# One-hot construction split between the scalar and vector engines, with activation and G stores moved to the scalar queue and the one-hot phase stretched over two U steps per round

A Trainium2 kernel in raw Bass, reviewed for correctness before it was run.

## The reference

~~~python
import jax, jax.numpy as jnp
from jax import lax
import numpy as np
D_MODEL = 1024
BATCH = 1
SEQ = 512
DEPTH = 1
CONV_WIDTH = D_MODEL
CONV_TAPS = 3
POOL_WIDTH = D_MODEL
POOL_WINDOWS = (2, 4, 8, 16)
N_POOL_GROUPS = len(POOL_WINDOWS)
POOL_GROUP = POOL_WIDTH // N_POOL_GROUPS
N_BRANCHES = 2
IN_COLS = 3 * CONV_WIDTH + POOL_WIDTH + N_BRANCHES * D_MODEL
PEER_HEADS = 8
N_KEYS = 128
N_EXPERTS = N_KEYS * N_KEYS
PEER_TOPK = 16
QUERY_DIM = 256
HALF_QUERY = QUERY_DIM // 2
TOKEN_CHUNK = 128
EPS = 1e-6
kernel_name = "hybrid_shortconv_pool_peer_block"
def rmsnorm(x, g):
    xf = x.astype(jnp.float32)
    y = xf * lax.rsqrt(jnp.mean(xf * xf, axis=-1, keepdims=True) + EPS)
    return (y * g.astype(jnp.float32)).astype(x.dtype)
def causal_short_conv(z, w):
    s = z.shape[1]
    zp = jnp.pad(z, ((0, 0), (CONV_TAPS - 1, 0), (0, 0)))
    y = w[0] * zp[:, 0:s]
    for k in range(1, CONV_TAPS):
        y = y + w[k] * zp[:, k:k + s]
    return y
def multiscale_causal_pool(p, w_grp, scale):
    b, s, _ = p.shape
    pf = p.astype(jnp.float32).reshape(b, s, N_POOL_GROUPS, POOL_GROUP)
    cs = jnp.cumsum(pf, axis=1)
    pos = jnp.arange(s)
    outs = []
    for g, win in enumerate(POOL_WINDOWS):
        c = cs[:, :, g]
        lag = jnp.pad(c, ((0, 0), (win, 0), (0, 0)))[:, :s]
        cnt = jnp.minimum(pos + 1, win).astype(jnp.float32)[None, :, None]
        outs.append((c - lag) / cnt - pf[:, :, g])
    pooled = jnp.stack(outs, axis=2).astype(p.dtype)
    mixed = jnp.einsum('bsgc,gcd->bsgd', pooled, w_grp)
    return mixed.reshape(b, s, POOL_WIDTH) * scale
def hybrid_mixer(xn, w_in, conv_w, w_conv_out, pool_w, pool_scale, w_pool_out, w_out):
    proj = xn @ w_in
    c0, c1, c2 = CONV_WIDTH, 2 * CONV_WIDTH, 3 * CONV_WIDTH
    c3 = c2 + POOL_WIDTH
    b_gate = proj[..., :c0]
    c_gate = proj[..., c0:c1]
    h = proj[..., c1:c2]
    p = proj[..., c2:c3]
    g_a = proj[..., c3:c3 + D_MODEL]
    g_b = proj[..., c3 + D_MODEL:]
    y_a = (b_gate * causal_short_conv(c_gate * h, conv_w)) @ w_conv_out
    y_b = multiscale_causal_pool(p, pool_w, pool_scale) @ w_pool_out
    merged = jax.nn.sigmoid(g_a) * y_a + jax.nn.sigmoid(g_b) * y_b
    return merged @ w_out
def peer(xn, w_query, sub_keys, expert_u, expert_v):
    b, s, d = xn.shape
    t = b * s
    xf = xn.reshape(t, d)
    q = (xf @ w_query).reshape(t, PEER_HEADS, 2, HALF_QUERY)
    scores = jnp.einsum('thpk,hpnk->thpn', q, sub_keys).astype(jnp.float32)
    v1, i1 = lax.top_k(scores[:, :, 0], PEER_TOPK)
    v2, i2 = lax.top_k(scores[:, :, 1], PEER_TOPK)
    cand = (v1[..., :, None] + v2[..., None, :]).reshape(t, PEER_HEADS, PEER_TOPK * PEER_TOPK)
    best, pos = lax.top_k(cand, PEER_TOPK)
    e1 = jnp.take_along_axis(i1, pos // PEER_TOPK, axis=-1)
    e2 = jnp.take_along_axis(i2, pos % PEER_TOPK, axis=-1)
    experts = (e1 * N_KEYS + e2).reshape(t, PEER_HEADS * PEER_TOPK)
    gates = jax.nn.softmax(best, axis=-1).reshape(t, PEER_HEADS * PEER_TOPK).astype(xn.dtype)
    def chunk_fn(args):
        xc, ic, gc = args
        u = expert_u[ic]
        a = jax.nn.gelu(jnp.einsum('cd,ced->ce', xc, u), approximate=False) * gc
        v = expert_v[ic]
        return jnp.einsum('ce,ced->cd', a, v)
    n_chunks = t // TOKEN_CHUNK
    out = lax.map(chunk_fn, (xf.reshape(n_chunks, TOKEN_CHUNK, d),
                             experts.reshape(n_chunks, TOKEN_CHUNK, -1),
                             gates.reshape(n_chunks, TOKEN_CHUNK, -1)))
    return out.reshape(b, s, d)
def setup_inputs(seed: int = 0) -> dict:
    key = jax.random.key(seed)
    ks = jax.random.split(key, 18)
    f32 = jnp.float32
    L, D = DEPTH, D_MODEL
    nrm = lambda k, shape, sc: (jax.random.normal(k, shape, f32) * sc)
    return {
        "x": jax.random.normal(ks[0], (BATCH, SEQ, D), f32),
        "norm_mix_g": 1.0 + nrm(ks[1], (L, D), 0.02),
        "w_in": nrm(ks[2], (L, D, IN_COLS), D ** -0.5),
        "conv_w": nrm(ks[3], (L, CONV_TAPS, CONV_WIDTH), CONV_TAPS ** -0.5),
        "w_conv_out": nrm(ks[4], (L, CONV_WIDTH, D), CONV_WIDTH ** -0.5),
        "pool_w": nrm(ks[5], (L, N_POOL_GROUPS, POOL_GROUP, POOL_GROUP), POOL_GROUP ** -0.5),
        "pool_scale": 1.0 + nrm(ks[6], (L, POOL_WIDTH), 0.02),
        "w_pool_out": nrm(ks[7], (L, POOL_WIDTH, D), POOL_WIDTH ** -0.5),
        "w_out": nrm(ks[8], (L, D, D), D ** -0.5),
        "norm_ffn_g": 1.0 + nrm(ks[9], (L, D), 0.02),
        "w_query": nrm(ks[10], (L, D, PEER_HEADS * QUERY_DIM), D ** -0.5),
        "sub_keys": nrm(ks[11], (L, PEER_HEADS, 2, N_KEYS, HALF_QUERY), HALF_QUERY ** -0.5),
        "expert_u": nrm(ks[12], (L, N_EXPERTS, D), D ** -0.5),
        "expert_v": nrm(ks[13], (L, N_EXPERTS, D), 0.5),
        "norm_final_g": 1.0 + nrm(ks[14], (D,), 0.02),
    }
def reference(x, norm_mix_g, w_in, conv_w, w_conv_out, pool_w, pool_scale, w_pool_out,
              w_out, norm_ffn_g, w_query, sub_keys, expert_u, expert_v, norm_final_g):
    h = x
    for l in range(DEPTH):
        xn = rmsnorm(h, norm_mix_g[l])
        h = h + hybrid_mixer(xn, w_in[l], conv_w[l], w_conv_out[l], pool_w[l],
                             pool_scale[l], w_pool_out[l], w_out[l])
        xn = rmsnorm(h, norm_ffn_g[l])
        h = h + peer(xn, w_query[l], sub_keys[l], expert_u[l], expert_v[l])
    return rmsnorm(h, norm_final_g)
_drawn_inputs = setup_inputs
def setup_inputs(seed=0):
    import zlib
    import numpy as np
    out = dict(_drawn_inputs(seed))
    spreads = {}
    factors = {}
    for name, (base, spread) in spreads.items():
        noise = np.random.default_rng([zlib.crc32(name.encode()), seed]).standard_normal(out[name].shape)
        drawn = base * np.exp(spread * noise) if base else spread * noise
        out[name] = __import__('jax').numpy.asarray(drawn.astype(out[name].dtype))
    for name, factor in factors.items():
        out[name] = (out[name] * factor).astype(out[name].dtype)
    return out
~~~

## The kernel before

This version passed the check below.

Parts that the change does not touch are left out, as marked.

~~~python
from contextlib import ExitStack
import numpy as np
import concourse.bass as bass
import concourse.mybir as mybir
F32, F32R, U32 = mybir.dt.float32, mybir.dt.float32r, mybir.dt.uint32
ALU, ACT, AX = mybir.AluOpType, mybir.ActivationFunctionType, mybir.AxisListType
P = 128
T = 512
D = 1024
NB = D // P
TAPS = 3
WINDOWS = (2, 4, 8, 16)
PAD = max(WINDOWS)
HEADS = 8
TOPK = 16
KEYS = 128
HALVES = 2 * HEADS
CHUNKS = T // P
UNITS = CHUNKS * HEADS
EPS = 1e-6
SLOTS = 4
LOWEST = -3.4028234663852886e38
N_IN, N_POOL = 4 * NB, len(WINDOWS)
AT_POOL = N_IN
AT_GATE = AT_POOL + N_POOL
AT_OUT = AT_GATE + 4 * NB
AT_QUERY = AT_OUT + NB
AT_U = AT_QUERY + HALVES
AT_V = AT_U + KEYS
N_TILES = AT_V + KEYS
GT = P
DT = T - GT
DENSE = slice(GT, T)
PAIRS = HEADS * TOPK
ROW_SLOTS = 4
TOPK_STEPS = UNITS // 2 - 3
ONEHOT_AT = TOPK_STEPS + 2
TOKENS_PER_STEP = 64
ONEHOT_STEPS = DT // TOKENS_PER_STEP
PLAIN_AT = ONEHOT_AT + ONEHOT_STEPS
U_STEPS = KEYS // SLOTS
TOKENS_PER_GROUP = 4
GROUPS_PER_STEP = TOKENS_PER_STEP // TOKENS_PER_GROUP
ROWS_ONEHOT = 2 * 8
ROWS_PLAIN = ROWS_ONEHOT + ONEHOT_STEPS * 4
PIECE = 32
N_PIECES = DT // PIECE
USES_GATE = NB
USES_OUT = USES_GATE + NB
USES_QUERY = USES_OUT + NB // SLOTS
USES_U = USES_QUERY + HALVES // SLOTS
USES_V = USES_U + U_STEPS
COL_G_MIX, COL_G_FFN, COL_G_FIN, COL_SCALE, COL_CONV = 0, 8, 16, 24, 32
COL_INV = COL_CONV + TAPS * NB
N_PARAMS = COL_INV + PAD
def ds(i, n=1):
    return bass.ds(i, n)
class MemoryMap:
    def __init__(self, nc, at):
        self.nc, self.at = nc, at
    def __call__(self, name, shape, dtype=F32):
        size = 4 * int(np.prod(shape[1:]))
        tensor = self.nc.alloc_sbuf_tensor_at(name, shape, dtype, offset=self.at)
        self.at += (size + 31) // 32 * 32
        return tensor
class Chain:
    def __init__(self, engine, sem):
        self.engine, self.sem, self.count, self.base = engine, sem, 0, 0
    def enter(self, i, per_pass):
        self.start, self.per_pass, self.count = self.base + self.count, per_pass, 0
        self.base = i * per_pass + self.start
    def leave(self, passes):
        assert self.count == self.per_pass, (self.count, self.per_pass)
        self.base, self.count = self.start + passes * self.per_pass, 0
    def did(self, instruction):
        instruction.then_inc(self.sem, 1)
        self.count += 1
    def wait(self):
        self.engine.wait_ge(self.sem, self.base + self.count)
    def hold(self, carrier):
        self.wait()
        self.engine.sem_inc(carrier, 1)
def build(nc, x_t, params_d, w_in_d, pool_d, gate_d, w_out_d, query_d, keys_d, u_d, v_d, u_rows, out_d,
          act_dram, g_dram):
    ctx = ExitStack()
    with ctx:
# ... lines 87 to 155 left out
        g_sb = g_build("g_sb", [P, 2, KEYS, PIECE])
        assert g_build.at <= peer.at
        v_part = MemoryMap(nc, fixed.at)
        act_in = v_part("act_in", [P, SLOTS, DT])
        g_in = v_part("g_in", [P, N_PIECES, SLOTS, PIECE])
        a_f = v_part("a_f", [P, 2, DT])
        a_hi = v_part("a_hi", [P, SLOTS, DT], F32R)
        a_lo = v_part("a_lo", [P, SLOTS, DT], F32R)
        assert v_part.at <= peer.at
        out_sb = MemoryMap(nc, fixed.at)("out_sb", [P, NB, T])
        bank = [ctx.enter_context(nc.psum_tensor(f"bank{b}", [P, T], F32)) for b in range(8)]
        def sem(name):
            return ctx.enter_context(nc.semaphore(name))
# ... lines 169 to 179 left out
        h_ready = sem("h_ready")
        xn_f = sem("xn_f")
        xn_h = sem("xn_h")
        xn_l = sem("xn_l")
        c_copied, p_copied = sem("c_copied"), sem("p_copied")
        uf_ready, uh_ready, ul_ready = sem("uf_ready"), sem("uh_ready"), sem("ul_ready")
        pf_ready, ph_ready, pl_ready = sem("pf_ready"), sem("ph_ready"), sem("pl_ready")
        mf_ready, mh_ready, ml_ready = sem("mf_ready"), sem("mh_ready"), sem("ml_ready")
        sigmoids = sem("sigmoids")
        gf_ready, gh_ready, gl_ready = sem("gf_ready"), sem("gh_ready"), sem("gl_ready")
        q_ready, scored, scores_ready = sem("q_ready"), sem("scored"), sem("scores_ready")
        act_ready = sem("act_ready")
        act_stored = [sem(f"act_stored{b}") for b in range(SLOTS)]
        shifted, exp_ready, gates_ready = sem("shifted"), sem("exp_ready"), sem("gates_ready")
        turned, turned_copied = sem("turned"), sem("turned_copied")
        onehots_ready, onehots_used = sem("onehots_ready"), sem("onehots_used")
        g_copied = sem("g_copied")
        g_stored = [sem(f"g_stored{k}") for k in range(2)]
        act_loaded = [sem(f"act_loaded{b}") for b in range(SLOTS)]
        g_loaded = sem("g_loaded")
        af_ready, ah_ready, al_ready = sem("af_ready"), sem("ah_ready"), sem("al_ready")
        acc_done = sem("acc_done")
        h2_ready, out_ready, out_stored = sem("h2_ready"), sem("out_ready"), sem("out_stored")
        ident_ready = sem("ident_ready")
        x_turned, x_tok_ready = sem("x_turned"), sem("x_tok_ready")
        rows_loaded = [sem(f"rows_loaded{k}") for k in range(ROW_SLOTS)]
        wait_carried = sem("wait_carried")
        rows_used = sem("rows_used")
        dots_gelu = sem("dots_gelu")
        tok_done = sem("tok_done")
        var_ready, root_ready = sem("var_ready"), sem("root_ready")
# ... lines 211 to 214 left out
        def _(sp):
            def load_raw(source, k, n, slot):
                if not isinstance(n, int) or n >= SLOTS:
                    sp.wait_ge(lo_done, n - SLOTS + 1)
                sp.dma_start(w_raw[:, slot, :], source[ds(k), :, :].rearrange("o p d -> (o p) d")
                             ).then_inc(raw_loaded[slot], 16)
            def load_all(source, first, count, start=0):
                with sp.Fori(start // SLOTS, count // SLOTS) as i:
                    for b in range(SLOTS):
                        load_raw(source, SLOTS * i + b, SLOTS * i + (first + b), b)
            for half in range(2):
                sp.dma_start(h_t[:, 4 * half:4 * half + 4, :], x_t[:, 4 * half:4 * half + 4, :]
# ... lines 227 to 240 left out
            for k in range(2):
                sp.wait_ge(g_stored[k], 16 * N_PIECES // 2)
            def load_v_group(g):
                for b in range(SLOTS):
                    load_raw(v_d, SLOTS * g + b, SLOTS * g + (AT_V + b), b)
                    if not isinstance(g, int):
                        sp.wait_ge(af_ready, SLOTS * g + (b - SLOTS + 1))
                    sp.wait_ge(act_stored[b], 16 * g + 16)
                    sp.dma_start(act_in[:, b, :], act_dram[ds(SLOTS * g + b), :, :].rearrange("o p t -> (o p) t")
                                 ).then_inc(act_loaded[b], 16)
                    if b == 0:
                        if not isinstance(g, int):
                            sp.wait_ge(af_ready, SLOTS * g)
                        sp.dma_start(g_in[:], g_dram[:, :, ds(SLOTS * g, SLOTS), :]).then_inc(g_loaded, 16)
            load_v_group(0)
            with sp.Fori(1, KEYS // SLOTS) as g:
                load_v_group(g)
            for j in range(NB):
# ... lines 259 to 262 left out
        def _(pool):
            pool.memset(ones[:], 1.0).then_inc(consts, 1)
            pool.memset(z_pad[:, 0:TAPS - 1], 0.0).then_inc(consts, 1)
            pool.memset(p_pad[:, 0:PAD], 0.0).then_inc(consts, 1)
            pool.memset(ident[:], 0.0).then_inc(consts, 1)
            pool.iota(iota_rank[:], pattern=[[1, TOPK]], base=0, channel_multiplier=0).then_inc(consts, 1)
            pool.iota(iota_key[:], pattern=[[1, KEYS]], base=0, channel_multiplier=0,
                      allow_small_or_imprecise_dtypes=True).then_inc(consts, 1)
            pool.wait_ge(consts, 6)
            pool.affine_select(out=ident[:], in_=ident[:], compare_op=ALU.not_equal, fill=1.0, base=0,
                               pattern=[[-1, P]], channel_multiplier=1).then_inc(consts, 1)
            def gather(table, r, slot):
                pool.wait_ge(rows_used, r + 1)
                pool.sem_inc(wait_carried, 1)
                pool.indirect_dma_start(out=rows[:, slot, :], out_offset=None,
                                        in_=table.rearrange("a p d -> (a p) d"),
                                        in_offset=bass.IndirectOffsetOnAxis(ap=row_index[:, slot:slot + 1], axis=0)
                                        ).then_inc(rows_loaded[slot], 16)
            def store_activations(step, gathers=0, at=0):
                for b in range(SLOTS):
                    for k in range(gathers * b, gathers * (b + 1)):
                        gather(u_rows, at + k, k % ROW_SLOTS)
                    pool.wait_ge(act_ready, SLOTS * step + (b + 1))
                    pool.dma_start(act_dram[ds(SLOTS * step + b), :, :].rearrange("o p t -> (o p) t"),
                                   act_out[:, b, :]).then_inc(act_stored[b], 16)
            with pool.Fori(0, TOPK_STEPS) as step:
                store_activations(step)
            with pool.Fori(0, 2) as s:
                store_activations(s + TOPK_STEPS, 2, 8 * s)
            with pool.Fori(0, ONEHOT_STEPS) as s:
                store_activations(s + ONEHOT_AT, 1, 4 * s + ROWS_ONEHOT)
                for k in range(2):
                    pool.wait_ge(g_copied, GROUPS_PER_STEP * s + (SLOTS + GROUPS_PER_STEP // 2 * (k + 1)))
                    pool.dma_start(g_dram[:, ds(2 * s + k), :, :].rearrange("p o e t -> p (o e) t"),
                                   g_sb[:, k, :, :]).then_inc(g_stored[k], 16)
            with pool.Fori(0, U_STEPS - PLAIN_AT) as s:
                store_activations(s + PLAIN_AT, 2, 8 * s + ROWS_PLAIN)
            with pool.Fori(0, PAIRS // ROW_SLOTS) as g:
                for slot in range(ROW_SLOTS):
                    gather(v_d, ROW_SLOTS * g + (PAIRS + slot), slot)
        @block.scalar
        def _(act):
            def root(count):
                act.wait_ge(var_ready, count)
                act.activation(scratch[:, 0, :], row_stat[:], ACT.Sqrt).then_inc(root_ready, 1)
            def split_weight(n, slot, times):
                act.wait_ge(raw_loaded[slot], 16 * times)
                if not isinstance(n, int) or n >= SLOTS:
                    act.wait_ge(job_done, n - SLOTS + 1)
                act.activation(w_hi[:, slot, :], w_raw[:, slot, :], ACT.Copy).then_inc(hi_done, 1)
            def norm_hi(base):
                for j in range(NB):
                    act.wait_ge(xn_f, base + j + 1)
                    act.activation(xn_hi[:, j, :], scratch[:, j % 2, :], ACT.Copy).then_inc(xn_h, 1)
            for j in range(NB):
                if j % 4 == 0:
                    act.wait_ge(x_loaded[j // 4], 16)
                if j >= 2:
                    act.wait_ge(summed, j - 1)
                act.activation(scratch[:, j % 2, :], h_t[:, j, :], ACT.Square).then_inc(squared, 1)
            split_weight(0, 0, 1)
            root(1)
# ... lines 325 to 327 left out
            split_weight(3, 3, 1)
            with act.Fori(0, NB) as i:
                act.wait_ge(job_done, SLOTS * i + 1)
                act.activation(p_pad[:, PAD:], bank[0][:], ACT.Copy).then_inc(p_copied, 1)
# ... lines 332 to 335 left out
                act.wait_ge(pf_ready, i + 1)
                act.activation(mix_hi[:, ds(i), :], pool_f[:], ACT.Copy).then_inc(ph_ready, 1)
                split_weight(SLOTS * i + 6, 2, i + 2)
                split_weight(SLOTS * i + 7, 3, i + 2)
                act.wait_ge(uf_ready, i + 1)
                act.activation(u_hi[:, ds(i), :], u_f[:], ACT.Copy).then_inc(uh_ready, 1)
            for g in range(N_POOL):
                act.wait_ge(job_done, AT_POOL + g + 1)
# ... lines 344 to 351 left out
                split_weight(AT_GATE + g, g, NB + 2)
            with act.Fori(0, NB) as i:
                for b, sig in ((0, sig_a), (1, sig_b)):
                    act.wait_ge(job_done, SLOTS * i + (AT_GATE + b + 1))
# ... lines 356 to 359 left out
                act.wait_ge(gf_ready, i + 1)
                act.activation(merged_hi[:, ds(i), :], scratch[:, 0, :], ACT.Copy).then_inc(gh_ready, 1)
            with act.Fori(0, NB // SLOTS) as i:
                for b in range(SLOTS):
                    split_weight(SLOTS * i + (AT_OUT + SLOTS + b), b, i + (2 * NB + 3))
                    act.wait_ge(h_ready, SLOTS * i + (b + 1))
                    act.activation(scratch[:, b % 2, :], h_t[:, ds(SLOTS * i + b), :], ACT.Square).then_inc(squared, 1)
            root(2)
            norm_hi(NB)
            with act.Fori(0, HALVES // SLOTS) as i:
                def copy_scores(b):
                    act.wait_ge(scored, SLOTS * i + (b + 1))
                    act.activation(scores[:, :, ds(SLOTS * i + b), :].rearrange("p c o n -> p c (o n)"),
                                   bank[4 + b][:].rearrange("p (c n) -> p c n", c=CHUNKS),
                                   ACT.Copy).then_inc(scores_ready, 1)
                for b in range(SLOTS):
                    act.wait_ge(job_done, SLOTS * i + (AT_QUERY + b + 1))
                    act.activation(q_sb[:, b, :], bank[b][:], ACT.Copy).then_inc(q_ready, 1)
                    split_weight(SLOTS * i + (AT_QUERY + SLOTS + b), b, i + (AT_QUERY // SLOTS + 2))
                    if b >= 1:
                        copy_scores(b - 1)
                copy_scores(SLOTS - 1)
            for k in range(2):
                act.wait_ge(x_turned, k + 1)
                act.activation(x_tok[:, k * T:(k + 1) * T], bank[4 + k][:], ACT.Copy).then_inc(x_tok_ready, 1)
            def gelu_tile(step, b):
                act.wait_ge(job_done, SLOTS * step + (AT_U + b + 1))
                if not isinstance(step, int) or step > 0:
                    act.wait_ge(act_stored[b], 16 * step)
                act.activation(act_out[:, b, :], bank[b][:, DENSE], ACT.Gelu).then_inc(act_ready, 1)
                split_weight(SLOTS * step + (AT_U + SLOTS + b), b, step + (AT_U // SLOTS + 2))
            def copy_g(s, q):
                if q % 8 == 0 and not isinstance(s, int):
                    act.wait_ge(g_stored[q // 8], 16 * s)
                act.wait_ge(onehots_used, GROUPS_PER_STEP * s + (SLOTS + q + 1))
                t = TOKENS_PER_GROUP * (q % 8)
                act.activation(g_sb[:, q // 8, :, t:t + TOKENS_PER_GROUP].rearrange("p e t -> p t e"),
                               bank[4 + q % SLOTS][:].rearrange("p (t e) -> p t e", e=KEYS),
                               ACT.Copy).then_inc(g_copied, 1)
            def g_step(s):
                for b in range(SLOTS):
                    gelu_tile(s + ONEHOT_AT, b)
                    for q in range(4 * b, 4 * b + 4):
                        copy_g(s, q)
            for b in range(SLOTS):
                gelu_tile(0, b)
            with act.Fori(1, TOPK_STEPS + 1) as step:
                for b in range(SLOTS):
                    gelu_tile(step, b)
            act.wait_ge(shifted, 1)
            act.activation(best[:], best[:], ACT.Exp).then_inc(exp_ready, 1)
            for b in range(SLOTS):
                gelu_tile(TOPK_STEPS + 1, b)
            for k, turned_to in enumerate((e1_t, e2_t, gate_t)):
                act.wait_ge(turned, k + 1)
                act.activation(turned_to[:], bank[4 + k][:, 0:DT], ACT.Copy).then_inc(turned_copied, 1)
            act.sem_inc(g_copied, SLOTS)
            g_step(0)
            with act.Fori(1, ONEHOT_STEPS) as s:
                g_step(s)
            with act.Fori(PLAIN_AT, U_STEPS - 1) as step:
                for b in range(SLOTS):
                    gelu_tile(step, b)
            def split_a(m, b):
                act.wait_ge(af_ready, m + 1)
                act.activation(a_hi[:, b, :], a_f[:, b % 2, :], ACT.Copy).then_inc(ah_ready, 1)
            for b in range(SLOTS):
                gelu_tile(U_STEPS - 1, b)
                split_a(b, b)
            act.wait_ge(rows_used, ROW_SLOTS + PAIRS)
            act.activation(dots[:], dots[:], ACT.Gelu).then_inc(dots_gelu, 1)
            with act.Fori(1, KEYS // SLOTS) as g:
                for b in range(SLOTS):
                    split_weight(SLOTS * g + (AT_V + b), b, g + (AT_V // SLOTS + 1))
                    split_a(SLOTS * g + b, b)
            for j in range(NB):
                act.wait_ge(h2_ready, j + 1)
                if j >= 2:
                    act.wait_ge(summed, NB + 1 + j - 1)
                act.activation(scratch[:, j % 2, :], h_t[:, j, :], ACT.Square).then_inc(squared, 1)
            root(3)
        @block.tensor
        def _(pe):
            def k_block(tensor, slot, k):
                return tensor[:, slot, k * P:(k + 1) * P]
            def tile_product(n, b, uses, act_hi, act_lo, parts=None, base=0, tokens=slice(0, T)):
                pe.wait_ge(lo_done, n + 1)
                pe.wait_ge(bank_free[b], uses)
                for k in range(NB):
                    if parts is not None:
                        pe.wait_ge(parts, base + k + 1)
                    hi, lo = k_block(w_hi, b, k), k_block(w_lo, b, k)
                    out = bank[b][:, tokens]
                    pe.matmul(out, hi, act_hi[:, k, tokens], start=k == 0, stop=False)
                    pe.matmul(out, hi, act_lo[:, k, tokens], start=False, stop=False)
                    last = pe.matmul(out, lo, act_hi[:, k, tokens], start=False, stop=k == NB - 1)
                last.then_inc(job_done, 1)
            pe.wait_ge(consts, 7)
            for j in range(NB):
# ... lines 459 to 465 left out
            for g in range(N_POOL):
# ... lines 467 to 469 left out
                for jo in range(2):
                    to = bank[4 + 2 * (g % 2) + jo]
                    for ki in range(2):
# ... lines 473 to 476 left out
                        last = pe.matmul(to[:], lo, x_hi, start=False, stop=ki == 1)
                last.then_inc(job_done, 1)
            with pe.Fori(0, NB) as i:
                for b, (a_h, a_l) in enumerate(((xn_hi, xn_lo), (xn_hi, xn_lo), (u_hi, u_lo), (mix_hi, mix_lo))):
# ... lines 481 to 488 left out
            pe.wait_ge(h_ready, NB + 1)
            pe.matmul(bank[4][:], ones[:], row_stat[:], start=True, stop=True).then_inc(summed, 1)
            pe.wait_ge(keys_loaded, 16)
            with pe.Fori(0, HALVES // SLOTS) as i:
                def score(b):
                    pe.wait_ge(q_ready, SLOTS * i + (b + 1))
                    for c in range(CHUNKS):
                        last = pe.matmul(bank[4 + b][:, c * KEYS:(c + 1) * KEYS], q_sb[:, b, c * P:(c + 1) * P],
                                         keys_t[:, ds(SLOTS * i + b), :].rearrange("p o n -> p (o n)"),
                                         start=True, stop=True)
                    last.then_inc(scored, 1)
                for b in range(SLOTS):
                    tile_product(SLOTS * i + (AT_QUERY + b), b, i + (USES_QUERY + 1), xn_hi, xn_lo,
                                 xn_l if b == 0 else None, NB)
                    if b >= 1:
                        score(b - 1)
# ... lines 505 to 507 left out
            for k in range(2):
                for j in range(4 * k, 4 * k + 4):
                    at = bank[4 + k][:, (j - 4 * k) * P:(j - 4 * k + 1) * P]
                    pe.matmul(at, xn_hi[:, j, 0:GT], ident_r[:], start=True, stop=False)
                    last = pe.matmul(at, xn_lo[:, j, 0:GT], ident_r[:], start=False, stop=True)
                last.then_inc(x_turned, 1)
            def u_tile(step, b):
                tile_product(SLOTS * step + (AT_U + b), b, step + (USES_U + 1), xn_hi, xn_lo, tokens=DENSE)
            with pe.Fori(0, ONEHOT_AT) as step:
                for b in range(SLOTS):
                    u_tile(step, b)
            pe.wait_ge(x_tok_ready, 2)
            pe.wait_ge(gates_ready, 1)
            for k, tensor in enumerate((e1, e2, best)):
                for c in range(1, CHUNKS):
                    last = pe.transpose(bank[4 + k][:, (c - 1) * P:c * P],
                                        tensor[:, c, :, :].rearrange("p h r -> p (h r)"), ident[:])
                last.then_inc(turned, 1)
            pe.sem_inc(onehots_used, SLOTS)
            with pe.Fori(0, ONEHOT_STEPS) as s:
                for b in range(SLOTS):
                    u_tile(s + ONEHOT_AT, b)
                    for q in range(4 * b, 4 * b + 4):
                        pe.wait_ge(onehots_ready, GROUPS_PER_STEP * s + (q + 1))
                        pe.wait_ge(g_copied, GROUPS_PER_STEP * s + (q + 1))
                        for t in range(TOKENS_PER_GROUP):
                            last = pe.matmul(bank[4 + q % SLOTS][:, t * KEYS:(t + 1) * KEYS],
                                             oh1[:, q % SLOTS, t, :], oh2[:, q % SLOTS, t, :],
                                             start=True, stop=True)
                        last.then_inc(onehots_used, 1)
            with pe.Fori(PLAIN_AT, U_STEPS) as step:
                for b in range(SLOTS):
                    u_tile(step, b)
            def v_tile(g, b, first=False, final=False):
                pe.wait_ge(lo_done, SLOTS * g + (AT_V + b + 1))
                pe.wait_ge(al_ready, SLOTS * g + (b + 1))
                for j in range(NB):
                    if first and j < SLOTS:
                        pe.wait_ge(bank_free[j], USES_V + 1)
                    hi, lo = k_block(w_hi, b, j), k_block(w_lo, b, j)
                    out = bank[j][:, DENSE]
                    pe.matmul(out, hi, a_hi[:, b, :], start=first, stop=False)
                    pe.matmul(out, hi, a_lo[:, b, :], start=False, stop=False)
                    last = pe.matmul(out, lo, a_hi[:, b, :], start=False, stop=final)
                last.then_inc(job_done, 1)
            pe.wait_ge(g_copied, SLOTS + DT // TOKENS_PER_GROUP)
            for b in range(SLOTS):
                v_tile(0, b, first=b == 0)
            with pe.Fori(1, KEYS // SLOTS - 1) as g:
                for b in range(SLOTS):
                    v_tile(g, b)
            for b in range(SLOTS):
                v_tile(KEYS // SLOTS - 1, b, final=b == SLOTS - 1)
            pe.wait_ge(tok_done, 1)
            for j in range(NB):
                pe.transpose(bank[j][:, 0:GT], out_tok[:, j * P:(j + 1) * P], ident[:]).then_inc(acc_done, 1)
            for j in range(NB):
                pe.wait_ge(squared, 2 * NB + j + 1)
                pe.matmul(bank[0][:], ones[:], scratch[:, j % 2, :], start=j == 0, stop=j == NB - 1
                          ).then_inc(summed, 1)
        @block.vector
        def _(dve):
            chain = Chain(dve, dve_step)
            norms = [0]
            def split_weight(n, slot):
                dve.wait_ge(hi_done, n + 1)
                dve.tensor_tensor(w_lo[:, slot, :], w_raw[:, slot, :], w_hi[:, slot, :].bitcast(F32),
# ... lines 575 to 672 left out
            with dve.Fori(0, NB) as i:
# ... lines 674 to 678 left out
                for b, sig in ((2, sig_a), (3, sig_b)):
# ... lines 680 to 683 left out
                    dve.sem_inc(bank_free[b], 1)
                dve.tensor_tensor(scratch[:, 0, :], sig_a[:], sig_b[:], ALU.add).then_inc(gf_ready, 1)
                dve.wait_ge(gh_ready, i + 1)
                dve.tensor_tensor(merged_lo[:, ds(i), :], scratch[:, 0, :], merged_hi[:, ds(i), :].bitcast(F32),
# ... lines 688 to 706 left out
            norm_apply(NB, COL_G_FFN)
            def u_split(step, b):
                dve.wait_ge(act_ready, SLOTS * step + (b + 1))
                dve.sem_inc(bank_free[b], 1)
                split_weight(SLOTS * step + (AT_U + SLOTS + b), b)
# ... lines 712 to 774 left out
            for i, (h, c) in enumerate(((0, 0), (0, 2), (1, 0)), 1):
                dve.wait_ge(scores_ready, SLOTS)
                retrieve(h, c, lambda b: q_split(i, b))
                chain.wait()
            retrieve(1, 2, lambda b: u_split(0, b))
            chain.wait()
            dve.wait_ge(scores_ready, HALVES)
            with dve.Fori(2, HEADS) as h:
                chain.enter(h - 2, 2 * 41)
                for k in range(2):
                    retrieve(h, 2 * k, lambda b: u_split(2 * h + (k - 3), b))
                    chain.wait()
            chain.leave(HEADS - 2)
            flat = lambda tensor: tensor[:, 0, :, :].rearrange("p h r -> p (h r)")
            for k in range(2):
                chain.did(dve.scalar_tensor_tensor(expert[:, k * PAIRS:(k + 1) * PAIRS], flat(e2), float(KEYS),
                                                   flat(e1), ALU.mult, ALU.add))
            chain.wait()
            chain.did(dve.tensor_copy(expert[:, 2 * PAIRS:], expert[:, 0:ROW_SLOTS]))
            chain.did(dve.tensor_copy(row_index[:], expert[:, 0:ROW_SLOTS]))
            chain.wait()
            dve.sem_inc(rows_used, ROW_SLOTS)
            over_ranks = lambda tensor: tensor[:].unsqueeze(3).broadcast_to([P, CHUNKS, HEADS, TOPK])
            chain.did(dve.tensor_copy(denom[:].unsqueeze(3), best[:, :, :, 0:1]))
            chain.wait()
            dve.tensor_tensor(best[:], best[:], over_ranks(denom), ALU.subtract).then_inc(shifted, 1)
            def use_row(r, slot, times, use):
                dve.wait_ge(rows_loaded[slot], 16 * times)
                dve.tensor_copy(row_index[:, slot:slot + 1], expert[:, ds(r + ROW_SLOTS)])
                use(r, slot).then_inc(rows_used, 1)
            def dot(r, slot):
                return dve.scalar_tensor_tensor(rows[:, slot, :], rows[:, slot, :], 1.0, x_tok[:], ALU.mult, ALU.mult,
                                                accum_out=dots[:, ds(r)])
            def u_dots(s, b, per_tile, at):
                for k in range(per_tile * b, per_tile * (b + 1)):
                    use_row(SLOTS * per_tile * s + (at + k), k % ROW_SLOTS,
                            per_tile * s + (at // ROW_SLOTS + k // ROW_SLOTS + 1), dot)
            dve.wait_ge(x_tok_ready, 2)
            for b in range(SLOTS):
                u_split(TOPK_STEPS, b)
                u_dots(0, b, 2, 0)
            dve.wait_ge(exp_ready, 1)
            chain.did(dve.tensor_reduce(denom[:], best[:], AX.X, ALU.add))
            chain.wait()
            chain.did(dve.reciprocal(denom[:], denom[:]))
            chain.wait()
            dve.tensor_tensor(best[:], best[:], over_ranks(denom), ALU.mult).then_inc(gates_ready, 1)
            for b in range(SLOTS):
                u_split(TOPK_STEPS + 1, b)
                u_dots(0, b, 2, 8)
            dve.wait_ge(turned_copied, 3)
            with dve.Fori(0, ONEHOT_STEPS) as s:
                for b in range(SLOTS):
                    for q in range(4 * b, 4 * b + 4):
                        dve.wait_ge(onehots_used, GROUPS_PER_STEP * s + (q + 1))
                        for t in range(TOKENS_PER_GROUP):
                            token = ds(TOKENS_PER_STEP * s + (TOKENS_PER_GROUP * q + t))
                            dve.tensor_scalar(oh1[:, q % SLOTS, t, :], iota_key[:], e1_t[:, token], None,
                                              ALU.is_equal)
                            last = dve.tensor_scalar(oh2[:, q % SLOTS, t, :], iota_key[:], e2_t[:, token],
                                                     gate_t[:, token], ALU.is_equal, ALU.mult)
                        last.then_inc(onehots_ready, 1)
                    u_split(s + ONEHOT_AT, b)
                    u_dots(s, b, 1, ROWS_ONEHOT)
            with dve.Fori(0, U_STEPS - 1 - PLAIN_AT) as s:
                for b in range(SLOTS):
                    u_split(s + PLAIN_AT, b)
                    u_dots(s, b, 2, ROWS_PLAIN)
            def mask(m, g, b):
                dve.wait_ge(act_loaded[b], 16 * g + 16)
                if b == 0:
                    dve.wait_ge(g_loaded, 16 * g + 16)
                if b < 2:
                    if not isinstance(g, int):
                        dve.wait_ge(al_ready, m - 1)
                else:
                    dve.wait_ge(al_ready, m - 1)
                dve.tensor_tensor(a_f[:, b % 2, :].rearrange("p (c t) -> p c t", t=PIECE),
                                  act_in[:, b, :].rearrange("p (c t) -> p c t", t=PIECE),
                                  g_in[:, :, b, :], ALU.mult).then_inc(af_ready, 1)
            def mask_lo(m, b):
                dve.wait_ge(ah_ready, m + 1)
                dve.tensor_tensor(a_lo[:, b, :], a_f[:, b % 2, :], a_hi[:, b, :].bitcast(F32), ALU.subtract
                                  ).then_inc(al_ready, 1)
            for b in range(SLOTS):
                mask(b, 0, b)
                u_split(U_STEPS - 1, b)
                mask_lo(b, b)
                u_dots(0, b, 2, PAIRS - 8)
            def accumulate(r, slot):
                return dve.scalar_tensor_tensor(out_tok[:], rows[:, slot, :], dots[:, ds(r - PAIRS)], out_tok[:],
                                                ALU.mult, ALU.add)
            def v_row(g, b):
                dve.wait_ge(rows_used, ROW_SLOTS * g + (PAIRS + b))
                use_row(ROW_SLOTS * (g - 1) + (PAIRS + b), b, g + PAIRS // ROW_SLOTS, accumulate)
            dve.wait_ge(dots_gelu, 1)
            chain.did(dve.tensor_tensor(dots[:], dots[:], flat(best), ALU.mult))
            chain.did(dve.memset(out_tok[:], 0.0))
            chain.wait()
            with dve.Fori(1, KEYS // SLOTS) as g:
                for b in range(SLOTS):
                    mask(SLOTS * g + b, g, b)
                    split_weight(SLOTS * g + (AT_V + b), b)
                    mask_lo(SLOTS * g + b, b)
                    v_row(g, b)
            for b in range(SLOTS):
                v_row(KEYS // SLOTS, b)
            dve.wait_ge(rows_used, ROW_SLOTS + 2 * PAIRS)
            dve.sem_inc(tok_done, 1)
            for j in range(NB):
# ... lines 885 to 896 left out
def kernel(x, norm_mix_g, w_in, conv_w, w_conv_out, pool_w, pool_scale, w_pool_out, w_out, norm_ffn_g,
           w_query, sub_keys, expert_u, expert_v, norm_final_g):
    import concourse.bacc as bacc
    from concourse.bass_utils import run_bass_kernel_spmd
    a = {k: np.asarray(v) for k, v in locals().items() if k not in ("bacc", "run_bass_kernel_spmd")}
    w = tiles(a["w_in"][0]).reshape(6, NB, P, D)
    by_block = lambda *parts: np.stack(parts, 1).reshape(-1, P, D)
# ... lines 904 to 923 left out
    aps = [nc.dram_tensor(k, v.shape, F32, kind="ExternalInput").ap() for k, v in arrays.items()]
    out = nc.dram_tensor("out", (P, NB, T), F32, kind="ExternalOutput").ap()
    act_dram = nc.dram_tensor("act_dram", (KEYS, P, DT), F32, kind="Internal").ap()
    g_dram = nc.dram_tensor("g_dram", (P, N_PIECES, KEYS, PIECE), F32, kind="Internal").ap()
# ... lines 928 to 931 left out
~~~

## The change

The change balances the PEER one-hot phase. The scalar engine now builds `oh1` as `Relu(1 - |e1 - key|)`, staged through `scratch`, while the vector engine builds only the gated `oh2`. A round of 64 tokens spans two U steps, so each weight tile carries two one-hot groups instead of four, and the row dots are redistributed as `(1, 2) * SLOTS` per round. Activation and G stores are issued from the scalar engine's DMA queue, leaving the Pool queue to run the expert row gathers back to back.

~~~diff
--- before.py
+++ after.py
@@ -34,16 +34,18 @@
 PAIRS = HEADS * TOPK
 ROW_SLOTS = 4
 TOPK_STEPS = UNITS // 2 - 3
 ONEHOT_AT = TOPK_STEPS + 2
-TOKENS_PER_STEP = 64
-ONEHOT_STEPS = DT // TOKENS_PER_STEP
-PLAIN_AT = ONEHOT_AT + ONEHOT_STEPS
+ROUND = 2
+TOKENS_PER_ROUND = 64
+ROUNDS = DT // TOKENS_PER_ROUND
+PLAIN_AT = ONEHOT_AT + ROUND * ROUNDS
 U_STEPS = KEYS // SLOTS
 TOKENS_PER_GROUP = 4
-GROUPS_PER_STEP = TOKENS_PER_STEP // TOKENS_PER_GROUP
+GROUPS_PER_ROUND = TOKENS_PER_ROUND // TOKENS_PER_GROUP
 ROWS_ONEHOT = 2 * 8
-ROWS_PLAIN = ROWS_ONEHOT + ONEHOT_STEPS * 4
+ROWS_OF_ROUND = (1, 2) * SLOTS
+ROWS_PLAIN = ROWS_ONEHOT + ROUNDS * sum(ROWS_OF_ROUND)
 PIECE = 32
 N_PIECES = DT // PIECE
 USES_GATE = NB
 USES_OUT = USES_GATE + NB
@@ -191,9 +193,12 @@
         act_ready = sem("act_ready")
         act_stored = [sem(f"act_stored{b}") for b in range(SLOTS)]
         shifted, exp_ready, gates_ready = sem("shifted"), sem("exp_ready"), sem("gates_ready")
         turned, turned_copied = sem("turned"), sem("turned_copied")
-        onehots_ready, onehots_used = sem("onehots_ready"), sem("onehots_used")
+        gaps_ready = sem("gaps_ready")
+        oh1_ready = sem("oh1_ready")
+        oh2_ready = sem("oh2_ready")
+        onehots_used = sem("onehots_used")
         g_copied = sem("g_copied")
         g_stored = [sem(f"g_stored{k}") for k in range(2)]
         act_loaded = [sem(f"act_loaded{b}") for b in range(SLOTS)]
         g_loaded = sem("g_loaded")
@@ -277,30 +282,12 @@
                 pool.indirect_dma_start(out=rows[:, slot, :], out_offset=None,
                                         in_=table.rearrange("a p d -> (a p) d"),
                                         in_offset=bass.IndirectOffsetOnAxis(ap=row_index[:, slot:slot + 1], axis=0)
                                         ).then_inc(rows_loaded[slot], 16)
-            def store_activations(step, gathers=0, at=0):
-                for b in range(SLOTS):
-                    for k in range(gathers * b, gathers * (b + 1)):
-                        gather(u_rows, at + k, k % ROW_SLOTS)
-                    pool.wait_ge(act_ready, SLOTS * step + (b + 1))
-                    pool.dma_start(act_dram[ds(SLOTS * step + b), :, :].rearrange("o p t -> (o p) t"),
-                                   act_out[:, b, :]).then_inc(act_stored[b], 16)
-            with pool.Fori(0, TOPK_STEPS) as step:
-                store_activations(step)
-            with pool.Fori(0, 2) as s:
-                store_activations(s + TOPK_STEPS, 2, 8 * s)
-            with pool.Fori(0, ONEHOT_STEPS) as s:
-                store_activations(s + ONEHOT_AT, 1, 4 * s + ROWS_ONEHOT)
-                for k in range(2):
-                    pool.wait_ge(g_copied, GROUPS_PER_STEP * s + (SLOTS + GROUPS_PER_STEP // 2 * (k + 1)))
-                    pool.dma_start(g_dram[:, ds(2 * s + k), :, :].rearrange("p o e t -> p (o e) t"),
-                                   g_sb[:, k, :, :]).then_inc(g_stored[k], 16)
-            with pool.Fori(0, U_STEPS - PLAIN_AT) as s:
-                store_activations(s + PLAIN_AT, 2, 8 * s + ROWS_PLAIN)
-            with pool.Fori(0, PAIRS // ROW_SLOTS) as g:
-                for slot in range(ROW_SLOTS):
-                    gather(v_d, ROW_SLOTS * g + (PAIRS + slot), slot)
+            for table, at in ((u_rows, 0), (v_d, PAIRS)):
+                with pool.Fori(0, PAIRS // ROW_SLOTS) as g:
+                    for slot in range(ROW_SLOTS):
+                        gather(table, ROW_SLOTS * g + (at + slot), slot)
         @block.scalar
         def _(act):
             def root(count):
                 act.wait_ge(var_ready, count)
@@ -387,21 +374,48 @@
                 if not isinstance(step, int) or step > 0:
                     act.wait_ge(act_stored[b], 16 * step)
                 act.activation(act_out[:, b, :], bank[b][:, DENSE], ACT.Gelu).then_inc(act_ready, 1)
                 split_weight(SLOTS * step + (AT_U + SLOTS + b), b, step + (AT_U // SLOTS + 2))
+                act.wait_ge(act_ready, SLOTS * step + (b + 1))
+                at = act_dram[SLOTS * step + b, :, :] if isinstance(step, int) else \
+                    act_dram[ds(SLOTS * step + b), :, :].rearrange("o p t -> (o p) t")
+                act.dma_start(at, act_out[:, b, :]).then_inc(act_stored[b], 16)
+            key_gap = lambda q: scratch[:, q % 2, :].rearrange("p (t n) -> p t n", n=KEYS)
+            def one_hots(s, q):
+                if q >= GROUPS_PER_ROUND:
+                    s, q = s + 1, q - GROUPS_PER_ROUND
+                group = GROUPS_PER_ROUND * s + q
+                act.wait_ge(onehots_used, group + 1)
+                if not isinstance(group, int) or group >= 2:
+                    act.wait_ge(oh1_ready, group - 1)
+                for t in range(TOKENS_PER_GROUP):
+                    last = act.activation(key_gap(q)[:, t, :], iota_key[:], ACT.Abs, scale=-1.0,
+                                          bias=e1_t[:, ds(TOKENS_PER_GROUP * group + t)])
+                last.then_inc(gaps_ready, 1)
+                act.wait_ge(gaps_ready, group + 1)
+                act.activation(oh1[:, q % SLOTS, :, :], key_gap(q), ACT.Relu, scale=-1.0,
+                               bias=ones[:, 0:1]).then_inc(oh1_ready, 1)
             def copy_g(s, q):
-                if q % 8 == 0 and not isinstance(s, int):
-                    act.wait_ge(g_stored[q // 8], 16 * s)
-                act.wait_ge(onehots_used, GROUPS_PER_STEP * s + (SLOTS + q + 1))
-                t = TOKENS_PER_GROUP * (q % 8)
-                act.activation(g_sb[:, q // 8, :, t:t + TOKENS_PER_GROUP].rearrange("p e t -> p t e"),
+                k, t = q // 8, TOKENS_PER_GROUP * (q % 8)
+                if q % 8 == 0 and (not isinstance(s, int) or s > 0):
+                    act.wait_ge(g_stored[k], 16 * s)
+                act.wait_ge(onehots_used, GROUPS_PER_ROUND * s + (SLOTS + q + 1))
+                act.activation(g_sb[:, k, :, t:t + TOKENS_PER_GROUP].rearrange("p e t -> p t e"),
                                bank[4 + q % SLOTS][:].rearrange("p (t e) -> p t e", e=KEYS),
                                ACT.Copy).then_inc(g_copied, 1)
-            def g_step(s):
-                for b in range(SLOTS):
-                    gelu_tile(s + ONEHOT_AT, b)
-                    for q in range(4 * b, 4 * b + 4):
+            def store_g(s, k):
+                act.wait_ge(g_copied, GROUPS_PER_ROUND * s + (SLOTS + 8 * (k + 1)))
+                act.dma_start(g_dram[:, ds(2 * s + k), :, :].rearrange("p o e t -> p (o e) t"),
+                              g_sb[:, k, :, :]).then_inc(g_stored[k], 16)
+            def g_round(s, last=False):
+                for b in range(ROUND * SLOTS):
+                    gelu_tile(ROUND * s + (ONEHOT_AT + b // SLOTS), b % SLOTS)
+                    for q in (2 * b, 2 * b + 1):
+                        if not last or q + 2 < GROUPS_PER_ROUND:
+                            one_hots(s, q + 2)
                         copy_g(s, q)
+                    if b % SLOTS == SLOTS - 1:
+                        store_g(s, b // SLOTS)
             for b in range(SLOTS):
                 gelu_tile(0, b)
             with act.Fori(1, TOPK_STEPS + 1) as step:
                 for b in range(SLOTS):
@@ -413,11 +427,14 @@
             for k, turned_to in enumerate((e1_t, e2_t, gate_t)):
                 act.wait_ge(turned, k + 1)
                 act.activation(turned_to[:], bank[4 + k][:, 0:DT], ACT.Copy).then_inc(turned_copied, 1)
             act.sem_inc(g_copied, SLOTS)
-            g_step(0)
-            with act.Fori(1, ONEHOT_STEPS) as s:
-                g_step(s)
+            for q in range(2):
+                one_hots(0, q)
+            g_round(0)
+            with act.Fori(1, ROUNDS - 1) as s:
+                g_round(s)
+            g_round(ROUNDS - 1, last=True)
             with act.Fori(PLAIN_AT, U_STEPS - 1) as step:
                 for b in range(SLOTS):
                     gelu_tile(step, b)
             def split_a(m, b):
@@ -523,14 +540,15 @@
                     last = pe.transpose(bank[4 + k][:, (c - 1) * P:c * P],
                                         tensor[:, c, :, :].rearrange("p h r -> p (h r)"), ident[:])
                 last.then_inc(turned, 1)
             pe.sem_inc(onehots_used, SLOTS)
-            with pe.Fori(0, ONEHOT_STEPS) as s:
-                for b in range(SLOTS):
-                    u_tile(s + ONEHOT_AT, b)
-                    for q in range(4 * b, 4 * b + 4):
-                        pe.wait_ge(onehots_ready, GROUPS_PER_STEP * s + (q + 1))
-                        pe.wait_ge(g_copied, GROUPS_PER_STEP * s + (q + 1))
+            with pe.Fori(0, ROUNDS) as s:
+                for b in range(ROUND * SLOTS):
+                    u_tile(ROUND * s + (ONEHOT_AT + b // SLOTS), b % SLOTS)
+                    for q in (2 * b, 2 * b + 1):
+                        pe.wait_ge(oh1_ready, GROUPS_PER_ROUND * s + (q + 1))
+                        pe.wait_ge(oh2_ready, GROUPS_PER_ROUND * s + (q + 1))
+                        pe.wait_ge(g_copied, GROUPS_PER_ROUND * s + (q + 1))
                         for t in range(TOKENS_PER_GROUP):
                             last = pe.matmul(bank[4 + q % SLOTS][:, t * KEYS:(t + 1) * KEYS],
                                              oh1[:, q % SLOTS, t, :], oh2[:, q % SLOTS, t, :],
                                              start=True, stop=True)
@@ -804,43 +822,41 @@
                 use(r, slot).then_inc(rows_used, 1)
             def dot(r, slot):
                 return dve.scalar_tensor_tensor(rows[:, slot, :], rows[:, slot, :], 1.0, x_tok[:], ALU.mult, ALU.mult,
                                                 accum_out=dots[:, ds(r)])
-            def u_dots(s, b, per_tile, at):
-                for k in range(per_tile * b, per_tile * (b + 1)):
-                    use_row(SLOTS * per_tile * s + (at + k), k % ROW_SLOTS,
-                            per_tile * s + (at // ROW_SLOTS + k // ROW_SLOTS + 1), dot)
+            def u_dots(s, per_pass, at, first, count):
+                for k in range(first, first + count):
+                    use_row(per_pass * s + (at + k), k % ROW_SLOTS,
+                            per_pass // ROW_SLOTS * s + (at // ROW_SLOTS + k // ROW_SLOTS + 1), dot)
             dve.wait_ge(x_tok_ready, 2)
             for b in range(SLOTS):
                 u_split(TOPK_STEPS, b)
-                u_dots(0, b, 2, 0)
+                u_dots(0, 8, 0, 2 * b, 2)
             dve.wait_ge(exp_ready, 1)
             chain.did(dve.tensor_reduce(denom[:], best[:], AX.X, ALU.add))
             chain.wait()
             chain.did(dve.reciprocal(denom[:], denom[:]))
             chain.wait()
             dve.tensor_tensor(best[:], best[:], over_ranks(denom), ALU.mult).then_inc(gates_ready, 1)
             for b in range(SLOTS):
                 u_split(TOPK_STEPS + 1, b)
-                u_dots(0, b, 2, 8)
+                u_dots(0, 8, 8, 2 * b, 2)
             dve.wait_ge(turned_copied, 3)
-            with dve.Fori(0, ONEHOT_STEPS) as s:
-                for b in range(SLOTS):
-                    for q in range(4 * b, 4 * b + 4):
-                        dve.wait_ge(onehots_used, GROUPS_PER_STEP * s + (q + 1))
+            with dve.Fori(0, ROUNDS) as s:
+                for b in range(ROUND * SLOTS):
+                    for q in (2 * b, 2 * b + 1):
+                        dve.wait_ge(onehots_used, GROUPS_PER_ROUND * s + (q + 1))
                         for t in range(TOKENS_PER_GROUP):
-                            token = ds(TOKENS_PER_STEP * s + (TOKENS_PER_GROUP * q + t))
-                            dve.tensor_scalar(oh1[:, q % SLOTS, t, :], iota_key[:], e1_t[:, token], None,
-                                              ALU.is_equal)
+                            token = ds(TOKENS_PER_ROUND * s + (TOKENS_PER_GROUP * q + t))
                             last = dve.tensor_scalar(oh2[:, q % SLOTS, t, :], iota_key[:], e2_t[:, token],
                                                      gate_t[:, token], ALU.is_equal, ALU.mult)
-                        last.then_inc(onehots_ready, 1)
-                    u_split(s + ONEHOT_AT, b)
-                    u_dots(s, b, 1, ROWS_ONEHOT)
+                        last.then_inc(oh2_ready, 1)
+                    u_split(ROUND * s + (ONEHOT_AT + b // SLOTS), b % SLOTS)
+                    u_dots(s, sum(ROWS_OF_ROUND), ROWS_ONEHOT, sum(ROWS_OF_ROUND[:b]), ROWS_OF_ROUND[b])
             with dve.Fori(0, U_STEPS - 1 - PLAIN_AT) as s:
                 for b in range(SLOTS):
                     u_split(s + PLAIN_AT, b)
-                    u_dots(s, b, 2, ROWS_PLAIN)
+                    u_dots(s, 8, ROWS_PLAIN, 2 * b, 2)
             def mask(m, g, b):
                 dve.wait_ge(act_loaded[b], 16 * g + 16)
                 if b == 0:
                     dve.wait_ge(g_loaded, 16 * g + 16)
@@ -859,9 +875,9 @@
             for b in range(SLOTS):
                 mask(b, 0, b)
                 u_split(U_STEPS - 1, b)
                 mask_lo(b, b)
-                u_dots(0, b, 2, PAIRS - 8)
+                u_dots(0, 8, PAIRS - 8, 2 * b, 2)
             def accumulate(r, slot):
                 return dve.scalar_tensor_tensor(out_tok[:], rows[:, slot, :], dots[:, ds(r - PAIRS)], out_tok[:],
                                                 ALU.mult, ALU.add)
             def v_row(g, b):
~~~

## The check

The check is the build for the chip, then a run in the instruction-level simulator with its race detector on. The run must end, and the outputs must be finite and agree with the reference within bounds. The ways it can end:

A. it passes
B. a data race: two accesses to the same memory (SBUF, PSUM or DRAM) that nothing orders, a PSUM bank conflict among them
C. a semaphore race: a wait that different increments can meet, or an increment or clear that is not ordered with a wait and can change what the wait sees
D. deadlock or hang: instructions wait on each other for ever, whether the build finds the cycle, the simulator stops, or the run times out
E. NaN or inf turns up in an output or on the way
F. wrong values: finite, but they differ from the reference by more than the check allows
G. a read of memory that was never written or still holds another tile's data, or an access out of bounds
H. the build refuses the kernel: no space, an operand or instruction that the hardware rules do not allow, or a check of the builder such as low-precision accumulation
I. the chip stops the program with an error

## The review, before the run

**Constants.** `ROUNDS` = 384/64 = 6, `PLAIN_AT` = 15 + 12 = 27 and `ROWS_PLAIN` = 16 + 6·12 = 88. The four plain steps take 32 rows, giving 120, and the last step takes 8, giving 128. ACT, PE and DVE all visit U steps 0..31 once. In `u_dots`, 12 and 8 are multiples of 4, so slot `k % ROW_SLOTS` and the load count are right.

**Gathers.** Row r waits for `rows_used` ≥ r+1, with 4 credits up front, so its slot's previous row has been used. Pool no longer waits on `act_ready`. DVE has already passed `u_split(12, b)`, hence `act_ready` ≥ 52, before it gives the credits, so the old order survives. Safe.

**Activation stores.** ACT waits for its own `act_ready` before `act.dma_start`, and the next gelu in that slot waits for `act_stored[b]` ≥ 16·step. One store per semaphore is in flight. SP's waits still hold.

**G stores.** `store_g` waits for `g_copied` ≥ 16s + 4 + 8(k+1), reached after b = 3 and b = 7. Reuse waits for `g_stored[k]` ≥ 16s. SP's final 96 = 6·16. PE's final 100 = 4 + 96. Safe.

**Deadlock.** ACT's `one_hots` leads `copy_g` by two groups. Group n needs group n−4 used, which PE does two tile positions earlier. DVE's `u_split` at position b serves PE at position b+4. The last round skips groups 16 and 17. No cycle found.

**PSUM banks 4..7.** PE's first G matmul follows ACT's turned copies through `oh2_ready`, because DVE waits for `turned_copied` ≥ 3. Safe.

**`oh1`, `oh2`.** PE waits for both ready semaphores. Both writers wait for `onehots_used` ≥ group + 1. Safe.

**`scratch`.** Abs to Relu is guarded by `gaps_ready`, and reuse by `oh1_ready` ≥ group − 1. Its earlier norm users are ordered through PE and `job_done`. `ones` and `iota_key` reach ACT through PE's `consts` wait.

**Numerics.** The keys are integers, so Abs gives 0 or at least 1, and Relu gives exactly 1 or 0.

**`e1_t`, the least trusted place.** ACT writes it with `act.activation(turned_to[:], bank[4 + k][:, 0:DT], ACT.Copy).then_inc(turned_copied, 1)`. Previously only DVE read it, after `dve.wait_ge(turned_copied, 3)`. Now ACT reads it as `bias=e1_t[:, ds(TOKENS_PER_GROUP * group + t)]`, and ACT never waits for `turned_copied`.

For group 0 the only wait is `onehots_used` ≥ 1. That is met by `pe.sem_inc(onehots_used, SLOTS)`, issued after the transposes, and PE has not waited for the copies either. The `oh1_ready` wait starts at group 2, and `act.sem_inc(g_copied, SLOTS)` is not waited on here. Group 1 has observed Abs group 0 completing, which covers the copy only if completion order is credited. Group 0 has observed nothing later than the copy.

From group 4 on, `onehots_used` ≥ 5 carries DVE's `turned_copied` wait through `oh2_ready`. The first reads therefore lack a completion edge from the write.

Program order on one engine does not supply that edge. The Trainium skill's VectorE page reports stale same-engine reads of a per-partition scalar with no semaphore, and mentions ScalarE too. The kernel guards such cases elsewhere: `Chain.wait`, the `rows_used` wait before each accumulate, and `gaps_ready` in this same function. A detector would report it rather than the comparison. It passes only if the detector treats ACT program order as enough.

**Build.** A register-held bias address on ACT and dynamic DMAs from ACT are new forms here. DVE already uses such scalars and SP such DMAs.

A 21%, B 65%, C 3%, D 4%, E 1%, F 1%, G 1%, H 3%, I 1%.

Forecast: B

## The result

The version failed with a data race.

~~~text
RaceCondition: Single-core race (core 0)
READ(e1_t_84) without proper synchronization with prior op WRITE(e1_t_84) which is Activation instruction #418, but this READ is only synchronized with Activation instructions through #415.
Prior Instruction I-1081 : ACT Activation wait:S[turned]>=1 out=[dt.float32@e1_t_84_set:[[384, 128], [1, 384]]] in=[dt.float32@bank4_set:[[512, 128], [1, 384]], 0, 1, 0] func=ActivationFunctionType.Copy  update:S[turned_copied]++1
Current Instruction I-1088 : ACT Activation wait:S[onehots_used]>=1 out=[dt.float32@scratch_55_set:[[1024, 128], [1, 128]]] in=[dt.float32@iota_key_60_set:[[128, 128], [1, 128]], dt.float32@e1_t_84_set:[[384, 128], [1, 1]], -1, 0] func=ActivationFunctionType.Abs 
~~~

## The repair

A later version passed the same check. Against the failing version:

~~~diff
--- before.py
+++ after.py
@@ -421,18 +421,19 @@
                 for b in range(SLOTS):
                     gelu_tile(step, b)
             act.wait_ge(shifted, 1)
             act.activation(best[:], best[:], ACT.Exp).then_inc(exp_ready, 1)
             for b in range(SLOTS):
                 gelu_tile(TOPK_STEPS + 1, b)
             for k, turned_to in enumerate((e1_t, e2_t, gate_t)):
                 act.wait_ge(turned, k + 1)
                 act.activation(turned_to[:], bank[4 + k][:, 0:DT], ACT.Copy).then_inc(turned_copied, 1)
+            act.wait_ge(turned_copied, 1)
             act.sem_inc(g_copied, SLOTS)
             for q in range(2):
                 one_hots(0, q)
             g_round(0)
             with act.Fori(1, ROUNDS - 1) as s:
                 g_round(s)
             g_round(ROUNDS - 1, last=True)
             with act.Fori(PLAIN_AT, U_STEPS - 1) as step:
                 for b in range(SLOTS):
~~~

## Why

The fault is a missing same-engine wait on `e1_t`. ACT writes it in the loop over `enumerate((e1_t, e2_t, gate_t))`, with `act.activation(turned_to[:], bank[4 + k][:, 0:DT], ACT.Copy).then_inc(turned_copied, 1)`. The change then makes ACT read it too, as the per-partition bias of the Abs in `one_hots`: `bias=e1_t[:, ds(TOKENS_PER_GROUP * group + t)]`. Between the two, ACT never waits for `turned_copied`.

The tool names both ends. I-1081 waits for `S[turned]>=1`, reads bank 4, writes `e1_t` and raises `turned_copied`, so it is the first of the three copies (k = 0). I-1088 is an Abs into `scratch` that reads `iota_key` and one column of `e1_t`. Its wait is `S[onehots_used]>=1`, and `onehots_used` is waited for as `group + 1`, so it belongs to group 0, from the `one_hots(0, q)` calls before `g_round(0)`.

That wait says nothing of the copy. The first four counts of `onehots_used` come from `pe.sem_inc(onehots_used, SLOTS)`, which PE issues after its transposes into banks 4 to 6. PE does not wait for ACT's copies out of those banks before it gives these counts. A value of 1 therefore means that PE got past its transposes and nothing later.

The other wait ahead of the Abs in `one_hots`, on `oh1_ready`, starts only at group 2, and the wait on `gaps_ready` comes after the Abs. `act.sem_inc(g_copied, SLOTS)` carries no completion of the copy either. So the newest ACT instruction known to be complete is the one the tool calls #415, and the write is #418.

The earlier version had no such read. Only DVE read `e1_t`, in the `is_equal` that built `oh1`, and DVE had already executed `dve.wait_ge(turned_copied, 3)`. When `oh1` moved to ACT, the reader moved and the wait stayed behind on DVE. From group 4 on the edge returns by a detour: `onehots_used` must reach 5, which needs PE's group 0, which needs `oh2_ready` from DVE after its `turned_copied` wait. Before that point, group 0 has no edge at all; groups 1 to 3 follow ACT's own wait on `gaps_ready`, which covers the copy only if ACT's completion order is credited.

The repair is one line after the copy loop: `act.wait_ge(turned_copied, 1)`. The increment is attached to the copy itself, so it marks a copy's completion; the three copies share the semaphore, so the value 1 stands for the first of them on the footing that ACT completes them in order, which the check accepted. The value 1 suffices because `e1_t` is the first tensor in the tuple and the only one of the three that `one_hots` reads. DVE keeps its own wait for all three.

The line stands before every `one_hots` call in ACT's stream, so it covers the later groups as well. It adds a true ordering and does not merely quiet the checker. That it stands ahead of `act.sem_inc(g_copied, SLOTS)` is not what matters.

The repair changes nothing else. The moved stores, the rounds, the row counts and the `scratch` staging passed the check as written and had no part in the failure.

The evidence does not show whether any value came out wrong.

## On a chip

Nothing shown settles whether a chip would return wrong values here. The Trainium skill's VectorE page reports stale reads, with no semaphore between consecutive instructions, of a just-written per-partition scalar on VectorE and of a ScalarE accumulator output used as the next op's scale, and says one intervening VectorE op removes the effect there. Here the copies of `e2_t` and `gate_t` lie between the write and the read, so harm is possible in principle but less likely, and this case is not measured.

## The review in hindsight

The forecast was right and named the exact write, read and semaphore. The step that decided it was to ask, for each tensor ACT newly reads, which wait of ACT's covers the write. For `e1_t` the answer was `onehots_used` ≥ 1, and tracing that to `pe.sem_inc(onehots_used, SLOTS)` showed that it precedes any knowledge of the copies. Comparing with the old reader, which sat behind `dve.wait_ge(turned_copied, 3)`, completed the argument.

The review also declined to take ACT's program order as an edge, for reasons that included guards the kernel has elsewhere, such as this function's own `gaps_ready` wait between Abs and Relu.

There is one small looseness. It says the skill page "mentions ScalarE too" without adding that the measured ScalarE case is an accumulator output used as the next op's scale, which is narrower than the copy-then-bias case here.

## What to carry to other kernels

When work moves from one engine to another, list every operand the moved instruction reads and check that the new engine's own waits, directly or through a chain of other waits, cover each producer's completion; the old engine's waits do not move along. If the new engine is also the producer, program order did not count here: the detector reported the read as unsynchronized, and the version with a wait on the semaphore the producing instruction raises passed. Start-up credits given by a plain `sem_inc` deserve a separate look, because the first trips can pass on them without the ordering that later trips inherit.
